# A change to a kernel

A Trainium2 kernel in Tile. Each change is traced through the code before it is run; then its result is given, and at the end why.

## The inputs

From the reference program:

~~~python
D_MODEL = 1024
BATCH = 1
SEQ = 512
DEPTH = 2
N_A_LAYERS = DEPTH // 2
N_B_LAYERS = DEPTH - N_A_LAYERS
SSM_EXPAND = 2
D_INNER = SSM_EXPAND * D_MODEL
SSM_HEAD_DIM = 64
SSM_HEADS = D_INNER // SSM_HEAD_DIM
SSM_GROUPS = 4
SSM_HEADS_PER_GROUP = SSM_HEADS // SSM_GROUPS
SSM_STATE = 128
SSM_CONV = 4
SSM_CHUNK = 128
SSM_CONV_DIM = D_INNER + 2 * SSM_GROUPS * SSM_STATE
SSM_IN_DIM = D_INNER + SSM_CONV_DIM + SSM_HEADS
ATT_HEAD_DIM = 64
ATT_HEADS = D_MODEL // (2 * ATT_HEAD_DIM)
ATT_V_DIM = 2 * ATT_HEAD_DIM
ATT_BLOCK = 128
K_DIM = ATT_HEADS * 2 * ATT_HEAD_DIM
V_TOTAL = ATT_HEADS * ATT_V_DIM
NUM_BUCKETS = 32
MAX_DISTANCE = 128
FFN_DIM = 256 * ((8 * D_MODEL // 3 + 255) // 256)
FFN_CONV = 3
EPS = 1e-6
kernel_name = 'yoco_mamba2_diffattn_convffn'
_drawn_inputs = setup_inputs
def setup_inputs(seed: int = 0) -> dict:
    key = jax.random.key(seed)
    ks = jax.random.split(key, 32)
    f32 = jnp.float32
    def nrm(k, shape, scale):
        return jax.random.normal(k, shape, f32) * scale
    def gain(k, shape):
        return 1.0 + 0.02 * jax.random.normal(k, shape, f32)
    na, nb = N_A_LAYERS, N_B_LAYERS
    dt = jnp.exp(jax.random.uniform(ks[6], (na, SSM_HEADS), f32)
                 * (math.log(0.1) - math.log(0.001)) + math.log(0.001))
    return {
        'x': nrm(ks[0], (BATCH, SEQ, D_MODEL), 1.0),
        'ssm_ln_g': gain(ks[1], (na, D_MODEL)),
        'ssm_in_w': nrm(ks[2], (na, D_MODEL, SSM_IN_DIM), D_MODEL ** -0.5),
        'ssm_conv_w': nrm(ks[3], (na, SSM_CONV, SSM_CONV_DIM), SSM_CONV ** -0.5),
        'ssm_conv_b': nrm(ks[4], (na, SSM_CONV_DIM), 0.02),
        'ssm_dt_bias': dt + jnp.log(-jnp.expm1(-dt)),
        'ssm_a_log': jnp.log(jax.random.uniform(ks[7], (na, SSM_HEADS), f32, 1.0, 16.0)),
        'ssm_d': gain(ks[8], (na, SSM_HEADS)),
        'ssm_norm_g': gain(ks[9], (na, D_INNER)),
        'ssm_out_w': nrm(ks[10], (na, D_INNER, D_MODEL), D_INNER ** -0.5),
        'kv_ln_g': gain(ks[11], (D_MODEL,)),
        'kv_w': nrm(ks[12], (D_MODEL, K_DIM + V_TOTAL), D_MODEL ** -0.5),
        'k_norm_g': gain(ks[13], (ATT_HEAD_DIM,)),
        'rel_bias': nrm(ks[14], (NUM_BUCKETS, ATT_HEADS), 0.5),
        'attn_ln_g': gain(ks[15], (nb, D_MODEL)),
        'q_w': nrm(ks[16], (nb, D_MODEL, K_DIM), D_MODEL ** -0.5),
        'q_norm_g': gain(ks[17], (nb, ATT_HEAD_DIM)),
        'lam_vecs': nrm(ks[18], (nb, 4, ATT_HEAD_DIM), 0.1),
        'subln_g': gain(ks[19], (nb, ATT_V_DIM)),
        'attn_out_w': nrm(ks[20], (nb, V_TOTAL, D_MODEL), V_TOTAL ** -0.5),
        'ffn_ln_g': gain(ks[21], (DEPTH, D_MODEL)),
        'ffn_up_w': nrm(ks[22], (DEPTH, D_MODEL, 2 * FFN_DIM), D_MODEL ** -0.5),
        'ffn_conv_w': nrm(ks[23], (DEPTH, FFN_CONV, 2 * FFN_DIM), FFN_CONV ** -0.5),
        'ffn_conv_b': nrm(ks[24], (DEPTH, 2 * FFN_DIM), 0.02),
        'ffn_down_w': nrm(ks[25], (DEPTH, FFN_DIM, D_MODEL), FFN_DIM ** -0.5),
    }
def setup_inputs(seed=0):
    import zlib
    import numpy as np
    out = dict(_drawn_inputs(seed))
    spreads = {}
    factors = {'ssm_d': 4.766,
     'ssm_norm_g': 3.038,
     'kv_ln_g': 4.692,
     'k_norm_g': 6.891,
     'attn_ln_g': 6.936,
     'q_norm_g': 6.978,
     'subln_g': 7.109,
     'ffn_ln_g': 3.266,
     'ffn_conv_b': 3.279}
    for name, (base, spread) in spreads.items():
        noise = np.random.default_rng([zlib.crc32(name.encode()), seed]).standard_normal(out[name].shape)
        drawn = base * np.exp(spread * noise) if base else spread * noise
        out[name] = jnp.asarray(drawn.astype(out[name].dtype))
    for name, factor in factors.items():
        out[name] = (out[name] * factor).astype(out[name].dtype)
    return out
~~~

## The kernel

This version passes the check below. Parts that the changes do not touch are left out, as marked.

~~~python
import math
from contextlib import ExitStack, nullcontext
import numpy as np
import concourse.bass as bass
from concourse import mybir
from concourse._compat import with_exitstack
F32 = mybir.dt.float32
F32R = mybir.dt.float32r
I32 = mybir.dt.int32
AF = mybir.ActivationFunctionType
ALU = mybir.AluOpType
AX = mybir.AxisListType
PSUM = bass.MemoryType.PSUM
DRAM = bass.MemoryType.DRAM
P = 128
T = 512
D = 1024
KB = D // P
NT = T // P
DI = 2048
NG = 4
NH = 32
HPG = 8
CONV_DIM = 3072
FFN = 2816
# ... lines 26 to 32 stand in the diff
LAM_INIT = 0.8 - 0.6 * math.exp(-0.3 * 1)
NBIAS = 640
@with_exitstack
def trunk_kernel(ctx: ExitStack, tc, x, ssm_ln_g, ssm_in_w, ssm_conv_w, ssm_conv_b, ssm_dt_bias,
                 ssm_a_log, ssm_d, ssm_norm_g, ssm_out_w, kv_ln_g, kv_w, k_norm_g, rel_bias,
                 attn_ln_g, q_w, q_norm_g, lam_vecs, subln_g, attn_out_w, ffn_ln_g, ffn_up_w,
                 ffn_conv_w, ffn_conv_b, ffn_down_w, out):
    nc = tc.nc
    act, dve, pool, pe, sync = nc.scalar, nc.vector, nc.gpsimd, nc.tensor, nc.sync
    cp = ctx.enter_context(tc.tile_pool(name="consts", bufs=1, side="right"))
    rp = ctx.enter_context(tc.tile_pool(name="residual", bufs=1, side="right"))
    wrp = ctx.enter_context(tc.tile_pool(name="raw", bufs=3, side="right"))
    gp = ctx.enter_context(tc.tile_pool(name="stream", bufs=1))
    wp = ctx.enter_context(tc.tile_pool(name="weights", bufs=3))
    pp = ctx.enter_context(tc.tile_pool(name="psum", bufs=4, space=PSUM))
    dp = ctx.enter_context(tc.tile_pool(name="scratch", bufs=1, space=DRAM))
    def mm_bank(name):
        return pp.tile([P, T], F32, tag="mm", name=name)
    def aux_bank(name):
        return pp.tile([P, T], F32, tag="aux", name=name)
    def w_cols(w, k0, nk, c0, ncol):
        return w[k0 * P:(k0 + nk) * P, c0:c0 + ncol].rearrange("(k p) c -> p k c", p=P), nk, ncol
    in_w, out_w = ssm_in_w[0], ssm_out_w[0]
    plan = []
    plan.append(("dt", *w_cols(in_w, 0, KB, DI + CONV_DIM, NH)))
    def in_chunk(col_block):
        return ("in%d" % col_block, *w_cols(in_w, 0, KB, col_block * P, P))
    def out_chunks(g):
        for c in range(4):
            plan.append(("out%d_%d" % (g, c), *w_cols(out_w, 4 * g, 4, c * 256, 256)))
    for g in range(NG):
        plan.append(in_chunk(32 + g))
        plan.append(in_chunk(36 + g))
        for b in range(4):
            plan.append(in_chunk(16 + 4 * g + b))
        for b in range(4):
            plan.append(in_chunk(4 * g + b))
        if g:
# ... lines 71 to 89 stand in the diff
            plan.append(("%s_%d" % (key, k), *w_cols(w, k, 2, c0, 512), gcol + k))
    tok_plan("k0", kv_w, 0, 32)
    tok_plan("q0", q_w[0], 0, 40)
    tok_plan("v0", kv_w, D, 32)
    tok_plan("k1", kv_w, 512, 32)
    tok_plan("q1", q_w[0], 512, 40)
    tok_plan("v1", kv_w, D + 512, 32)
    for i in range(2):
        for c in range(4):
            plan.append(("ao%d_%d" % (i, c), *w_cols(attn_out_w[0], 4 * i, 4, c * 256, 256)))
# ... lines 100 to 102 left out
    state = {"next": 0, "use": 0}
    pin = tc.keep_in_program_order
    class Weights:
        def __init__(self, i, behind=None):
            self.key, src, self.nk, self.ncol = plan[i][:4]
            self.gcol = plan[i][4] if len(plan[i]) > 4 else None
            self.n = self.nk * self.ncol
            self.raw = wrp.tile([P, 1024], F32, tag="raw", name="wr_" + self.key)
            if behind is not None:
                pin(act.activation(self.raw[:, 0:1], behind[:, 0:1], AF.Copy))
            sync.dma_start(self.cols(self.raw), src)
        def cols(self, t):
            return t[:, :self.n].rearrange("p (k c) -> p k c", k=self.nk)
        def high(self):
            self.wh = wp.tile([P, 1024], F32R, tag="wh", name="wh_" + self.key)
            self.wl = wp.tile([P, 1024], F32R, tag="wl", name="wl_" + self.key)
            return act.activation(self.wh[:, :self.n], self.raw[:, :self.n], AF.Copy)
        def halves(self):
            self.wh = wp.tile([P, 1024], F32R, tag="wh", name="wh_" + self.key)
            self.wl = wp.tile([P, 1024], F32R, tag="wl", name="wl_" + self.key)
            for i in range(2):
                h = slice(i * self.n // 2, (i + 1) * self.n // 2)
                pin(act.activation(self.wh[:, h], self.raw[:, h], AF.Copy))
        def low(self, eng=dve):
            ready.append((self.key, self.cols(self.wh), self.cols(self.wl)))
            return eng.tensor_tensor(out=self.wl[:, :self.n], in0=self.raw[:, :self.n],
                                     in1=self.wh[:, :self.n].bitcast(F32), op=ALU.subtract)
        def split(self):
            if self.gcol is None:
                self.high()
                self.low()
                return
            wh = self.wh = wp.tile([P, 1024], F32R, tag="wh", name="wh_" + self.key)
            wl = self.wl = wp.tile([P, 1024], F32R, tag="wl", name="wl_" + self.key)
            for k in range(self.nk):
                ks = slice(k * self.ncol, (k + 1) * self.ncol)
                g = c2[:, self.gcol + k:self.gcol + k + 1]
                act.activation(wh[:, ks], self.raw[:, ks], AF.Copy, scale=g)
                dve.scalar_tensor_tensor(out=wl[:, ks], in0=self.raw[:, ks], scalar=g,
                                         in1=wh[:, ks].bitcast(F32), op0=ALU.mult, op1=ALU.subtract)
            ready.append((self.key, self.cols(wh), self.cols(wl)))
        def both(self):
            self.w = wp.tile([P, 1024], F32R, tag="wh", name="w_" + self.key)
            wv = self.w[:, :2 * self.n].rearrange("p (k j c) -> p k j c", k=self.nk, j=2)
            pin(act.activation(wv[:, :, 0, :], self.cols(self.raw), AF.Copy))
            pin(dve.tensor_tensor(out=wv[:, :, 1, :], in0=self.cols(self.raw),
                                  in1=wv[:, :, 0, :].bitcast(F32), op=ALU.subtract))
            return wv
    pin = tc.keep_in_program_order
    def emit_chunk():
        i = state["next"]
# ... lines 154 to 160 stand in the diff
    def chunk(key):
        while state["next"] <= state["use"] + AHEAD and state["next"] < len(plan):
            emit_chunk()
        state["use"] += 1
        k, h, l = ready.pop(0)
        assert k == key, (k, key)
        return h, l
    def mm3(ps, wh, wl, xh, xl, start, stop):
        pe.matmul(ps, wh, xh, start=start, stop=False)
        pe.matmul(ps, wh, xl, start=False, stop=False)
        return pe.matmul(ps, wl, xh, start=False, stop=stop).ins
    def mm3_low_last(ps, wh, wl, xh, xl):
        pe.matmul(ps, wh, xh, start=True, stop=False)
        pe.matmul(ps, wl, xh, start=False, stop=False)
        pe.matmul(ps, wh, xl, start=False, stop=True)
# ... lines 176 to 186 left out
    g1 = cp.tile([P, KB], F32, name="g1")
    rs = cp.tile([P, NT], F32, name="rs")
    xTt = rp.tile([P, KB, T], F32, name="xT")
    xT = [xTt[:, k, :] for k in range(KB)]
    xgh = [gp.tile([P, T], F32R, name="xgh%d" % k) for k in range(KB)]
    xgl = [gp.tile([P, T], F32R, name="xgl%d" % k) for k in range(KB)]
# ... lines 193 to 198 left out
    bp = ctx.enter_context(tc.tile_pool(name="between", bufs=1, side="right"))
# ... lines 200 to 202 left out
    def param(dst, src, n):
        ps = aux_bank("pst")
        pe.transpose(ps[:, :n], src, ident[:n, :n])
        act.activation(dst, ps[:, :n], AF.Copy)
    def rsqrt(v, pl, name, shape, n):
# ... lines 208 to 214 left out
        for _ in range(3):
            dve.tensor_tensor(out=t, in0=v, in1=v, op=ALU.mult)
            dve.scalar_tensor_tensor(out=t, in0=t, scalar=-0.5, in1=m, op0=ALU.mult, op1=ALU.mult)
            last = dve.scalar_tensor_tensor(out=v, in0=t, scalar=1.5, in1=v, op0=ALU.add, op1=ALU.mult)
        return last.ins
    with tc.tile_pool(name="ph0", bufs=1) as p0:
        xt = [p0.tile([P, D], F32, name="xt%d" % b) for b in range(NT)]
        st0 = p0.tile([KB, P], F32, name="st0")
        st1 = p0.tile([120, P], F32, name="st1")
# ... lines 224 to 236 left out
        warm = aux_bank("warm")
        for _ in range(9):
            pin(pe.matmul(warm[:, :P], ones, ones, start=True, stop=True))
        sq = p0.tile([P, D], F32, name="xsq")
        def square(b):
            pin(act.activation(sq, xt[b], AF.Square, accum_out=rs[:, b:b + 1]))
        banks = {}
        order = (0, 2, 4, 6, 1, 3, 5, 7), (0, 2, 1, 3, 4, 6, 5, 7)
        def part(j, k):
            return banks[j, k // 2][:, (k % 2) * H:(k % 2 + 1) * H]
        def cols(j):
# ... lines 248 to 252 left out
        def low(j, k):
# ... lines 254 to 295 left out
        (wh, wl) = (c0.cols(c0.wh), c0.cols(c0.wl))
# ... lines 297 to 378 left out
        ps_b1 = mm_bank("ps_in36")
        (wh, wl) = (c1_.cols(c1_.wh), c1_.cols(c1_.wl))
        for k in range(KB):
            pin(pe.matmul(ps_b1, wh[:, k, :], xgh[k], start=k == 0, stop=False))
            pin(pe.matmul(ps_b1, wh[:, k, :], xgl[k], start=False, stop=False))
            b1_end = pin(pe.matmul(ps_b1, wl[:, k, :], xgh[k], start=False, stop=k == KB - 1))
        state["rs"] = rsqrt(rs, p0, "x", [P, NT], D)
        ps = aux_bank("pst")
# ... lines 387 to 395 left out
    def params_b():
# ... lines 397 to 404 left out
        dve.tensor_tensor(out=nlam[:, 1:2], in0=le[:, 1:2], in1=le[:, 0:1], op=ALU.subtract)
        dve.tensor_scalar(out=nlam[:, 1:2], in0=nlam[:, 1:2], scalar1=-LAM_INIT, scalar2=None, op0=ALU.add)
    def scaled(k, gcol):
        if gcol is None:
            act.activation(xgh[k], xT[k], AF.Copy)
            dve.tensor_tensor(out=xgl[k], in0=xT[k], in1=xgh[k].bitcast(F32), op=ALU.subtract)
            return
        g = c2[:, gcol + k:gcol + k + 1]
        act.activation(xgh[k], xT[k], AF.Copy, scale=g)
        dve.scalar_tensor_tensor(out=xgl[k], in0=xT[k], scalar=g, in1=xgh[k].bitcast(F32),
                                 op0=ALU.mult, op1=ALU.subtract)
    def rsqrt_act(v, pl, name, shape, n):
# ... lines 417 to 420 left out
        act.activation(v, v, AF.Exp, scale=-0.5)
# ... lines 422 to 424 left out
    def token_rsqrt(acc, pl, name, n):
        ps = aux_bank("tr_" + name)
        for b in range(NT):
            pe.transpose(ps[:, b * P:(b + 1) * P], acc[:, b * P:(b + 1) * P], ident)
# ... lines 429 to 432 left out
    def along_tokens(r, name):
        ps = aux_bank("al_" + name)
# ... lines 435 to 440 left out
    def lead_in(main, fill, num):
        left = True
        while left:
            next(main)
            for _ in range(num):
                left = left and next(fill, run) is not run
# ... lines 447 to 451 left out
                owed -= den
                next(fill, None)
        run(fill)
    def chain(*gens):
        for g in gens:
            yield from g
    class Norm:
        def __init__(self, pl, name):
            self.pl, self.name = pl, name
            self.acc = pl.tile([P, T], F32, tag="nacc", name="nacc_" + name)
        def add(self, k):
            if k == 0:
                act.activation(self.acc, xT[k], AF.Square)
                return
            sq = self.pl.tile([P, T], F32, tag="nsq", name="nsq_%s%d" % (self.name, k), bufs=2)
            act.activation(sq, xT[k], AF.Square)
            (dve if k == KB - 1 else pool).tensor_tensor(out=self.acc, in0=self.acc, in1=sq, op=ALU.add)
        def row(self, col):
            ps = along_tokens(col, "n" + self.name)
            r = self.pl.tile([P, T], F32, tag="nr", name="nr_" + self.name)
            act.activation(r, ps, AF.Copy)
            return r
        def col(self):
            return token_rsqrt(self.acc, self.pl, "n" + self.name, D)
    def add_to_stream(k, ps, gcol, norm):
        dve.tensor_tensor(out=xT[k], in0=ps, in1=xT[k], op=ALU.add)
        if norm is not None:
            scaled(k, gcol)
            norm.add(k)
    with tc.tile_pool(name="ssm_y", bufs=1) as yp, tc.tile_pool(name="ssm", bufs=1) as sp:
        def in_block(key):
            wh, wl = chunk(key)
            if key in ("in32", "in36"):
                return ps_b0 if key == "in32" else ps_b1
            ps = mm_bank("ps_" + key)
            for k in range(KB):
                state["last"] = mm3(ps, wh[:, k, :], wl[:, k, :], xgh[k], xgl[k], k == 0, k == KB - 1)
            return ps
        def conv_block(j, key, dst):
# ... lines 491 to 495 left out
            act.activation(tmp, u, AF.Identity, bias=c1[:, 96 + j:97 + j], scale=w(3))
# ... lines 497 to 501 left out
        with tc.issue_after(b1_end.ins):
            act.activation(rr[0], along_tokens(rs, "x"), AF.Copy)
        dtT = sp.tile([P, T], F32, tag="ctmp", name="dtT", bufs=2)[:2 * NH, :]
        act.activation(dtT, ps_dt[:2 * NH, :], AF.Copy)
        ps = aux_bank("ps_dtt")
# ... lines 507 to 512 left out
        s_, s2, po, A = [early[:, i * P:(i + 1) * P] for i in range(4)]
# ... lines 514 to 521 left out
        act.activation(s_, po, AF.Exp, scale=-1.0)
        dve.tensor_scalar(out=po, in0=s_, scalar1=2.0, scalar2=None, op0=ALU.add)
        dve.reciprocal(po, po)
        dve.tensor_tensor(out=s_, in0=s_, in1=po, op=ALU.mult)
        dve.tensor_tensor(out=s2, in0=s_, in1=s_, op=ALU.mult)
# ... lines 527 to 529 left out
        dve.scalar_tensor_tensor(out=po, in0=po, scalar=1.0, in1=s_, op0=ALU.add, op1=ALU.mult)
# ... lines 531 to 536 left out
        ps = aux_bank("ps_dec")
# ... lines 538 to 552 left out
        ps = aux_bank("ps_cum")
# ... lines 554 to 562 left out
        class Chunk:
# ... lines 564 to 650 left out
            def outputs(self):
                g, c, cs = self.g, self.c, self.cs
                ps = self.y
                for b in range(4):
                    x_ = self.xs[:, b, cs]
# ... lines 656 to 659 left out
        def out_proj(g, yh, yl, norm):
            for c in range(4):
                wh, wl = chunk("out%d_%d" % (g, c))
# ... lines 663 to 678 left out
        def z_steps(g, zs):
            for b in range(4):
                wh, wl = chunk("in%d" % (4 * g + b))
# ... lines 682 to 711 left out
        def woven(cs, g, zs):
# ... lines 713 to 723 left out
            with tc.manual_schedule(engines={mybir.EngineType.PE}):
                behind = 5 if g == 1 else 0
# ... lines 726 to 728 left out
        def normed(g, xs, rt):
            with tc.issue_after(state["last"]):
                r = along_tokens(rt, "g%d" % g)
            yh, yl = [], []
            for b in range(4):
                h = yp.tile([P, T], F32R, tag="yh", name="yh%d_%d" % (g, b), bufs=5)
                l = yp.tile([P, T], F32R, tag="yl", name="yl%d_%d" % (g, b), bufs=5)
                dve.scalar_tensor_tensor(out=xs[b], in0=xs[b], scalar=c2[:, 4 * g + b:4 * g + b + 1],
                                         in1=r, op0=ALU.mult, op1=ALU.mult)
                act.activation(h, xs[b], AF.Copy)
                dve.tensor_tensor(out=l, in0=xs[b], in1=h.bitcast(F32), op=ALU.subtract)
                yh.append(h)
                yl.append(l)
# ... lines 742 to 744 left out
        for g in range(NG):
# ... lines 746 to 767 left out
            acc = None
            for b in range(4):
                dve.tensor_tensor(out=xs[b], in0=xs[b], in1=zs[b], op=ALU.mult)
                sq = sp.tile([P, T], F32, tag="gsq", name="gsq%d_%d" % (g, b), bufs=2)
                act.activation(sq, xs[b], AF.Square)
                if b == 0:
                    acc = sq
                else:
                    a2 = sp.tile([P, T], F32, tag="gacc", name="gacc%d_%d" % (g, b), bufs=2)
                    (pool if b == 1 and g else dve).tensor_tensor(out=a2, in0=acc, in1=sq, op=ALU.add)
                    acc = a2
            factor = lambda: token_rsqrt(acc, sp, "g%d" % g, 512)
# ... lines 780 to 782 left out
            elif g < NG - 1:
# ... lines 784 to 795 left out
    def ffn(l, norm, bp, gnext, nnext):
        with tc.tile_pool(name="ffn_h%d" % l, bufs=1) as hp, tc.tile_pool(name="ffn%d" % l, bufs=1) as fp:
            rr = []
            def products(j, p, c=None):
                key = "%s%d_%d" % ("gu"[j], l, p)
                wh, wl = chunk(key)
                ps = mm_bank("ps_" + key)
                for k in range(KB):
                    last = mm3(ps, wh[:, k, :], wl[:, k, :], xgh[k], xgl[k], k == 0, k == KB - 1)
                    if c is not None and k == KB - 2:
                        with tc.issue_after(last):
                            rr.append(norm.row(c))
                return ps
            def taps(j, p, ps):
                key = "%s%d_%d" % ("gu"[j], l, p)
# ... lines 811 to 817 stand in the diff
                act.activation(v, u, AF.Identity, bias=col(3), scale=col(2))
                for s in range(1, 3):
                    dve.scalar_tensor_tensor(out=v[:, s:], in0=u[:, :T - s], scalar=col(2 - s),
                                             in1=v[:, s:], op0=ALU.mult, op1=ALU.add)
                return v
            if nnext is None:
                xr = fp.tile([P, NT, D], F32, name="xr")
            def residual(j):
                for b in range(2 * j, 2 * j + 2):
                    for c in range(2):
                        pt = aux_bank("xr%d_%d" % (b, c))
                        for m in range(4):
# ... lines 830 to 871 stand in the diff
                    sh = hp.tile([P, 7, 256], F32R, tag="sh", name="sh%d" % p, bufs=4)
                    sl = hp.tile([P, 7, 256], F32R, tag="sl", name="sl%d" % p, bufs=4)
                    sides.append((sh, sl, h))
                    parts = [(slice(0, 1), h[:, 0:1, :])]
                else:
# ... lines 877 to 883 stand in the diff
                    act.activation(sh[:, o], v, AF.Copy)
                    dve.tensor_tensor(out=sl[:, o], in0=v, in1=sh[:, o].bitcast(F32), op=ALU.subtract)
            def down_tokens(p0, n, sides, last):
                nq = n // 2
                side = {"1": 0, "2": 1, "4": 2, "5": 3, "6": 4, "7": 5, "3": 6}
                def products(m, bs, qs, pss, first=True, end=True, cols=slice(0, 512)):
                    for low in range(2):
                        for b in bs:
                            for q in qs:
                                h, w = (t[:, side[m], b * P:(b + 1) * P] for t in sides[q][:2])
                                if low:
                                    pe.matmul(pss[b], h, ws[q][1][:, cols], start=False, stop=end and q == qs[-1])
                                    continue
                                pe.matmul(pss[b], h, ws[q][0][:, cols], start=first and q == qs[0], stop=False)
                                pe.matmul(pss[b], w, ws[q][0][:, cols], start=False, stop=False)
                def add(t, v, op=ALU.add):
                    dve.tensor_tensor(out=t, in0=t, in1=v, op=op)
                def to(b, c, n=512):
                    return xr[:, b, c:c + n]
                def store(b, c, eng):
                    eng.dma_start(out[0, b * P:(b + 1) * P, c:c + 256], to(b, c, 256))
                def stores(bs, c):
# ... lines 906 to 917 stand in the diff
                        if not cut:
                            products(m, range(2), qs, pss, q0 == 0, qs[-1] == nq - 1)
                    if cut:
                        products(m, (0,), range(nq), pss)
                    for b in range(2):
                        r = run_sum[:, b, :]
                        if m == "1":
                            add(to(b, 0), pss[b])
                            act.activation(r, pss[b], AF.Copy)
                        elif m == "2":
                            add(to(b, 0), pss[b])
                        elif m == "5":
                            add(to(b, 512), pss[b])
                            add(to(2 + b, 512), pss[b])
                        elif m == "7":
                            seven = pss
                        elif m == "6":
                            add(r, pss[b])
                            add(to(b, 512), r, ALU.subtract)
                            add(r, seven[b])
                            add(to(2 + b, 512), r, ALU.subtract)
                            add(to(2 + b, 0), r)
                        elif m == "3":
                            add(to(b, 512), pss[b])
                        elif not (cut and b):
                            add(to(2 + b, 0), pss[b])
                    if last and m in "263":
                        stores((2, 3) if m == "6" else (0, 1), 0 if m == "2" else 512)
                    if cut:
                        stores((2,), 0)
                        products(m, (1,), range(nq - 1), pss)
                        add(to(3, 0), pss[1])
                        for j in range(2):
                            end = aux_bank("end%d" % j)[:, :256]
# ... lines 952 to 960 stand in the diff
                        ps.append(products(1, p, norm.col()))
                    ga = taps(0, p, ps[0])
                    act.activation(ga, ga, AF.Silu)
# ... lines 964 to 997 stand in the diff
    with tc.tile_pool(name="att_o", bufs=1) as op_, tc.tile_pool(name="att", bufs=1) as ap:
        rts = []
        late = []
        rb = ap.tile([AH, 32], F32, name="rb")
        bd = dp.tile([AH, NBIAS], F32, name="bd")
        pool.dma_start(rb, rel_bias.rearrange("b h -> h b"))
        hb = NBIAS // 2
        for i in range(2):
            bv = ap.tile([AH, hb], F32, tag="p1", name="bv%d" % i, bufs=3)
            if i == 0:
                pool.memset(bv[:, 0:P - 1], NEG)
            for b, a, e in _ranges():
                a, e = max(a - i * hb, 0), min(e - i * hb, hb)
                if a < e:
                    src = rb[:, 0:e - a] if b == 0 else rb[:, b:b + 1].to_broadcast([AH, e - a])
                    pool.tensor_copy(bv[:, a:e], src)
            pool.dma_start(bd[:, i * hb:(i + 1) * hb], bv)
        kT = [ap.tile([P, 4, T], F32, name="kT%d" % i) for i in range(2)]
        qT = [ap.tile([P, 4, T], F32, name="qT%d" % i) for i in range(2)]
        vt = [ap.tile([P, D], F32, name="vt%d" % b) for b in range(NT)]
        def proj(key, evac):
            pss = [mm_bank("ps_%s_%d" % (key, b)) for b in range(NT)]
            for k0 in range(0, KB, 2):
                wh, wl = chunk("%s_%d" % (key, k0))
                for b in range(NT):
                    ts = slice(b * P, (b + 1) * P)
                    for k in range(k0, k0 + 2):
                        st, sp_ = k == 0, k == KB - 1
                        pe.matmul(pss[b], xgh[k][:, ts], wh[:, k - k0, :], start=st, stop=False)
                        pe.matmul(pss[b], xgh[k][:, ts], wl[:, k - k0, :], start=False, stop=False)
                        pe.matmul(pss[b], xgl[k][:, ts], wh[:, k - k0, :], start=False, stop=sp_)
                    if late and late[0][0] == (k0, b):
                        late.pop(0)[1]()
                    if b % 2:
                        if k0 == 0 and b == 3:
                            if not rts:
                                tc.keep_in_program_order(
                                    act.preload_act_table_set("natural_log_exp_and_others"))
                                rts.append(norm_kv.col())
                        if k0 + 2 == KB:
                            for i in (b - 1, b):
                                evac(i, pss[i], rts[0])
                        yield
        def qk(key, dst, gcol, where):
            kn, ss = [], ap.tile([P, NT, 8], F32, tag="qss", name="ss" + key, bufs=2)
            def evac(b, ps, rt):
                t = ap.tile([P, T], F32, tag="kn", name="kn%s_%d" % (key, b), bufs=4)
                s = ap.tile([P, T], F32, tag="ksq", name="ksq%s_%d" % (key, b), bufs=1)
                act.activation(t, ps, AF.Copy, scale=rt[:, b:b + 1])
                act.activation(s, t, AF.Square)
                dve.reduce_sum(ss[:, b, :], s.rearrange("p (a q) -> p a q", a=8), axis=AX.X)
                kn.append(t)
# ... lines 1050 to 1055 left out
            def turned(bs):
                for b in bs:
                    ps = aux_bank("kt%s_%d" % (key, b))
                    for h in range(4):
                        pe.transpose(ps[:, h * P:(h + 1) * P], kn[b][:, h * P:(h + 1) * P], ident)
                    act.activation(dst[:, :, b * P:(b + 1) * P], ps.rearrange("p (h t) -> p h t", h=4),
                                   AF.Copy, scale=c2[:, gcol:gcol + 1])
            for at, bs in zip(where, ((0, 1), (2, 3))):
                late.append((at, lambda bs=bs: turned(bs)))
        def vproj(key, i):
            def evac(b, ps, rt):
                act.activation(vt[b][:, i * 512:(i + 1) * 512], ps, AF.Copy, scale=rt[:, b:b + 1])
# ... lines 1068 to 1070 left out
        class Unit:
            def __init__(self, h, part, st):
                self.h, self.part, self.st = h, part, st
                self.tag = "%d_%d" % (h, part)
# ... lines 1075 to 1077 left out
            def logits(self):
                h, tag, st = self.h, self.tag, self.st
                if self.part == 0:
                    st["tb"] = ap.tile([P, T], F32, tag="tb", name="tb%d" % h, bufs=2)
                    tr = ap.tile([P, T], F32, tag="tr", name="tr%d" % h, bufs=1)
                    sync.dma_start(tr, bass.AP(tensor=bd.tensor, offset=h * NBIAS, ap=[[1, P], [1, T]]))
                    dve.tensor_copy(st["tb"], tr[:, ::-1])
# ... lines 1085 to 1088 left out
                self.p = [ap.tile([P, T], F32, tag="p%d" % m, name="lg%s_%d" % (tag, m), bufs=3)
                          for m in range(2)]
                pss = [aux_bank("lg%s_%d" % (tag, m)) for m in range(2)]
                for j, i in enumerate(self.ii):
                    n = (i + 1) * P
                    c = slice(self.off[j], self.off[j] + n)
                    for m in range(2):
                        rows = slice(64 * m, 64 * (m + 1))
                        pe.matmul(pss[m][:, c], qT[i2][rows, h4, i * P:(i + 1) * P], kT[i2][rows, h4, :n],
                                  start=True, stop=True)
                for j, i in enumerate(self.ii):
                    n = (i + 1) * P
                    c = slice(self.off[j], self.off[j] + n)
                    for m in range(2):
                        dve.tensor_tensor_reduce(self.p[m][:, c], pss[m][:, c],
                                                 st["tb"][:, (3 - i) * P:], 1.0, -3.0e38,
# ... lines 1105 to 1112 left out
            def weigh(self):
# ... lines 1114 to 1119 left out
                for j, i in enumerate(self.ii):
                    c = slice(self.off[j], self.off[j] + (i + 1) * P)
# ... lines 1122 to 1131 left out
            def values(self):
                h = self.h
                if self.part == 0:
                    self.st["ot"] = ap.tile([P, NT, P], F32, tag="ot", name="ot%d" % h, bufs=2)
# ... lines 1136 to 1141 left out
                for j, i in enumerate(self.ii):
                    act.activation(self.st["ot"][:, i, :], ps[:, j * P:(j + 1) * P], AF.Copy,
                                   scale=self.rc[:, j, 0:1])
        def normed_out(h, st):
            ot = st["ot"]
            sq = ap.tile([P, T], F32, tag="ksq", name="osq%d" % h, bufs=1)
# ... lines 1148 to 1164 left out
        def attn_out(i, norm, ms):
            pss, ws = {}, {}
            def part(m, k):
# ... lines 1168 to 1172 left out
                cols = slice(m % 2 * P, (m % 2 + 1) * P)
# ... lines 1174 to 1183 left out
        def last_out(norm):
            w = chunk("ao1_0")
            pss = [mm_bank("ps_ao1_%d" % m) for m in range(2)]
            def part(m, ks):
                for k in ks:
                    cols = slice(m * P, (m + 1) * P)
# ... lines 1190 to 1199 left out
        with tc.manual_schedule(engines={mybir.EngineType.PE}):
# ... lines 1201 to 1205 left out
            for h in range(AH):
                st = {}
# ... lines 1208 to 1294 left out
def kernel(**inputs):
# ... lines 1296 to 1300 left out
    def add(name, a):
        arrays[name] = a
        args.append(nc.dram_tensor(name, a.shape, mybir.dt.from_np(a.dtype), kind="ExternalInput").ap())
    for name in _INS:
        add("in_%s_dram" % name, np.ascontiguousarray(inputs[name]))
    args.append(nc.dram_tensor("out_0_dram", (1, T, D), F32, kind="ExternalOutput").ap())
# ... lines 1307 to 1310 left out
~~~

## The check

Each version is built for the chip and then run in the instruction-level simulator with its race detector on. The run must end, and the outputs must be finite and agree with the reference within bounds. A version can fail by a data race, a semaphore race, a deadlock, NaN or inf, wrong values, a read of memory that it has not written, or a refusal by the build. The simulator fills memory that was never written with NaN and refuses most reads of bytes that still belong to an earlier tile. Tile gives a tile its slot at its first write; tiles of one tag take their slots in the order in which the code first writes them, while other ready work may be reordered; a deadlock over slots is found when the kernel is built. The race detector takes semaphore waits and drains, with what follows from them, as order. Queue order serves between TensorE's matmuls and transposes, except in the row-tile case below; on another engine it does not order a compute instruction's write after an earlier compute instruction's read, whatever the distance. It also counts as data races, when nothing orders them, two engines on one PSUM bank and 32-partition quadrant, reads included; two matmuls from different row tiles of one tiling mode into one bank and quadrant; and two Pool instructions in which different Q7 cores both read or both write the same 16 partitions, the cores being counted from each operand's start partition. A wait on an engine's compute instruction covers its earlier compute instructions. Most reads of SBUF or PSUM bytes last written under another tensor's name are refused, padding included.

## Change 1, to the kernel above

~~~diff
--- before.py
+++ after.py
@@ -26,7 +26,7 @@
 NPAIR = FFN // P
 HALF = 12
 PARTS_D = (0, 8), (8, 16), (16, 22)
-SEVEN = "1257634"
+SEVEN = "1257643", "1257634"
 AH = 8
 EPS = 1e-6
 NEG = -1.0e30
@@ -71,19 +71,14 @@
             out_chunks(g - 1)
     out_chunks(NG - 1)
     def ffn_plan(l):
-        for p0, p1 in PARTS_D if l else ((0, HALF), (HALF, NPAIR)):
+        for p0, p1 in PARTS_D:
             for p in range(p0, p1):
                 plan.append(("g%d_%d" % (l, p), *w_cols(ffn_up_w[l], 0, KB, p * P, P)))
                 plan.append(("u%d_%d" % (l, p), *w_cols(ffn_up_w[l], 0, KB, FFN + p * P, P)))
-            if l == 1:
-                for m in SEVEN:
-                    for q0 in range(0, (p1 - p0) // 2, 2):
-                        plan.append(("s%s_%d_%d" % (m, p0, q0), (m, p0, q0, min(2, (p1 - p0) // 2 - q0))))
-                continue
-            for c in range(4):
-                for k in range(p0, p1, 4):
-                    plan.append(("d%d_%d_%d" % (l, c, k),
-                                 *w_cols(ffn_down_w[l], k, min(4, p1 - k), c * 256, 256)))
+            nq = (p1 - p0) // 2
+            for m in SEVEN[l]:
+                for c in range(0, nq, 2) if l else range(2):
+                    plan.append(("s%d%s_%d_%d" % (l, m, p0, c), (l, m, p0, c, min(2, nq - c) if l else nq)))
     ffn_plan(0)
     def tok_plan(key, w, c0, gcol):
         for k in range(0, KB, 2):
@@ -154,7 +149,7 @@
         if i < len(plan):
             state["next"] = i + 1
             if len(plan[i]) == 2:
-                state["combine"](plan[i][0], *plan[i][1])
+                state["combine"](plan[i][0], *plan[i][1][1:])
                 return
             with tc.issue_after(state["rs"]) if i < 5 else nullcontext():
                 Weights(i).split()
@@ -811,7 +806,7 @@
                 r = rr[0]
                 col = lambda t: cf[l][:, 88 * j + 22 * t + p:88 * j + 22 * t + p + 1]
                 u = fp.tile([P, T], F32, tag="u", name="u" + key, bufs=3)
-                v = fp.tile([P, T], F32, tag="v%d" % j, name="v" + key, bufs=3 if j or nnext is not None else 4)
+                v = fp.tile([P, T], F32, tag="v%d" % j, name="v" + key, bufs=3 if j else 4)
                 if nnext is None and key in ("g1_1", "u1_1"):
                     residual(j)
                 dve.tensor_tensor(out=u, in0=ps, in1=r, op=ALU.mult)
@@ -830,42 +825,52 @@
                             pe.transpose(pt[:, m * P:(m + 1) * P], xT[4 * c + m][:, b * P:(b + 1) * P], ident)
                         act.activation(xr[:, b, c * 512:(c + 1) * 512], pt, AF.Copy)
             raws = {}
-            def source(p0, q0, nq, j, i):
-                src = ffn_down_w[l][(p0 + 2 * q0) * P:(p0 + 2 * q0 + 2 * nq) * P, i * 512:(i + 1) * 512]
+            ncol = 512 if l else 256
+            def source(p0, c, nq, j, i):
+                p0, i = (p0 + 2 * c, i) if l else (p0, 2 * c + i)
+                src = ffn_down_w[l][p0 * P:(p0 + 2 * nq) * P, i * ncol:(i + 1) * ncol]
                 return src.rearrange("(k j p) c -> j p k c", j=2, p=P)[j]
             def view(t, nq):
-                return t[:, :nq * 512].rearrange("p (k c) -> p k c", k=nq)
-            def plus(t, p0, q0, nq, j, i):
-                pool.dma_start(view(t, nq), source(p0, q0, nq, j, i), accum_op=ALU.add)
+                return t[:, :nq * ncol].rearrange("p (k c) -> p k c", k=nq)
+            def plus(t, p0, c, nq, j, i):
+                pool.dma_start(view(t, nq), source(p0, c, nq, j, i), accum_op=ALU.add)
             def ahead(p0, n, behind):
-                for k, j, i in ("z", 0, 0), ("x", 0, 1), ("y", 1, 1):
-                    for q0 in range(0, n // 2, 2):
-                        c, nq = q0 // 2, min(2, n // 2 - q0)
-                        pool.tensor_copy(raws[k][c][:, 0:1], behind[:, 0:1])
-                        sync.dma_start(view(raws[k][c], nq), source(p0, q0, nq, j, i))
-            def combine(key, m, p0, q0, nq):
-                c, n = q0 // 2, nq * 512
-                if m == "2":
+                for k, j, i in (("z", 0, 0), ("x", 0, 1), ("y", 1, 1)) if l else (("x", 0, 0), ("z", 0, 1)):
+                    for c in range(0, n // 2, 2) if l else range(2):
+                        nq = min(2, n // 2 - c) if l else n // 2
+                        t = raws[k][c // 2 if l else c]
+                        pool.tensor_copy(t[:, 0:1], behind[:, 0:1])
+                        sync.dma_start(view(t, nq), source(p0, c, nq, j, i))
+                        if k == "z" and not l:
+                            plus(t, p0, c, nq, 1, 1)
+            def combine(key, m, p0, c, nq):
+                n = nq * ncol
+                if m == "2" or (m == "4" and not l):
                     t = wrp.tile([P, 1024], F32, tag="raw", name="wr_" + key)
-                    sync.dma_start(view(t, nq), source(p0, q0, nq, 1, 0))
+                    sync.dma_start(view(t, nq), source(p0, c, nq, 1, 0 if l or m == "2" else 1))
+                elif l:
+                    t = raws["x" if m == "7" else "y" if m == "3" else "z"][c // 2]
+                    if m == "7":
+                        dve.tensor_tensor(out=t[:, :n], in0=t[:, :n], in1=raws["y"][c // 2][:, :n], op=ALU.add)
                 else:
-                    t = raws["x" if m == "7" else "y" if m == "3" else "z"][c]
-                    if m == "7":
-                        dve.tensor_tensor(out=t[:, :n], in0=t[:, :n], in1=raws["y"][c][:, :n], op=ALU.add)
+                    t = raws["x" if m in "17" else "z"][c]
                 wh = wp.tile([P, 1024], F32R, tag="wh", name="wh_" + key)
                 wl = wp.tile([P, 1024], F32R, tag="wl", name="wl_" + key)
                 act.activation(wh[:, :n], t[:, :n], AF.Copy)
                 dve.tensor_tensor(out=wl[:, :n], in0=t[:, :n], in1=wh[:, :n].bitcast(F32), op=ALU.subtract)
                 ready.append((key, view(wh, nq), view(wl, nq)))
-                if m in "156":
-                    plus(t, p0, q0, nq, *{"1": (0, 1), "5": (1, 1), "6": (1, 0)}[m])
+                more = ({"1": (0, 1), "5": (1, 1), "6": (1, 0)} if l else {"1": (0, 1), "5": (0, 0), "6": (1, 0)}).get(m)
+                if more:
+                    plus(t, p0, c, nq, *more)
+            state["combine"] = combine
+            raws["z"] = [fp.tile([P, 1024], F32, name="wz%d_%d" % (l, c)) for c in range(2)]
             if nnext is None:
-                raws["z"] = [fp.tile([P, 1024], F32, name="wz%d" % c) for c in range(2)]
                 for i, k in enumerate("xy"):
                     raws[k] = [xTt[:, 4 * i + 2 * c:4 * i + 2 * c + 2, :].rearrange("p k t -> p (k t)")
                                for c in range(2)]
-                state["combine"] = combine
-                run_sum = fp.tile([P, 2, T], F32, name="run_sum")
+            else:
+                raws["x"] = [fp.tile([P, 1024], F32, name="wx%d_%d" % (l, c)) for c in range(2)]
+            run_sum = fp.tile([P, 2, T], F32, name="run_sum%d" % l)
             def operands(p, ga, sides):
                 h = ga.rearrange("p (i t) -> p i t", i=2)
                 if p % 2 == 0:
@@ -877,7 +882,9 @@
                     sh, sl, e = sides[-1]
                     s = fp.tile([P, 4, 256], F32, tag="sums", name="sums%d" % p, bufs=1)
                     for o, a, b, op in ((0, e[:, 1], h[:, 1], ALU.subtract), (1, s[:, 0], e[:, 0], ALU.subtract),
-                                        (2, e[:, 0], e[:, 1], ALU.subtract), (3, h[:, 0], s[:, 1], ALU.add)):
+                                        (2, e[:, 0], e[:, 1], ALU.subtract), (3, h[:, 0], s[:, 1], ALU.add)) if l else (
+                                       (0, e[:, 1], e[:, 0], ALU.subtract), (1, h[:, 1], s[:, 0], ALU.subtract),
+                                       (2, e[:, 1], h[:, 1], ALU.subtract), (3, h[:, 0], s[:, 1], ALU.subtract)):
                         dve.tensor_tensor(out=s[:, o], in0=a, in1=b, op=op)
                     parts = [(slice(3, 7), s), (slice(1, 3), h)]
                 for o, v in parts:
@@ -906,12 +913,12 @@
                     for b in bs:
                         for j in range(2):
                             store(b, c + 256 * j, sync if j else act)
-                for m in SEVEN:
+                for m in SEVEN[1]:
                     pss = [(aux_bank if m in "273" else mm_bank)("ps_s%s_%d_%d" % (m, p0, b)) for b in range(2)]
                     cut = last and m == "4"
                     ws = {}
                     for q0 in range(0, nq, 2):
-                        wh, wl = chunk("s%s_%d_%d" % (m, p0, q0))
+                        wh, wl = chunk("s1%s_%d_%d" % (m, p0, q0))
                         qs = range(q0, min(nq, q0 + 2))
                         for q in qs:
                             ws[q] = wh[:, q - q0, :], wl[:, q - q0, :]
@@ -952,9 +959,60 @@
                             products(m, (1,), [nq - 1], {1: end}, cols=slice(256 * j, 256 * (j + 1)))
                             add(to(3, 256 * j, 256), end)
                             store(3, 256 * j, act if j else sync)
-            for p0, p1 in PARTS_D if nnext is None else ((0, HALF), (HALF, NPAIR)):
-                last = p1 == NPAIR
-                hh, hl, sides = [], [], []
+            def down_features(p0, n, sides, last):
+                nq = n // 2
+                side = {"1": 0, "2": 1, "3": 2, "5": 3, "6": 4, "7": 5, "4": 6}
+                halves = lambda ps: ps.rearrange("p (a t) -> p a t", a=2)
+                def add(c, i, h, v, op=ALU.add):
+                    x_ = xTt[:, 4 * c + 2 * i:4 * c + 2 * i + 2, h * 256:(h + 1) * 256]
+                    dve.tensor_tensor(out=x_, in0=x_, in1=v, op=op)
+                def ended(c, i):
+                    if last:
+                        for k in range(4 * c + 2 * i, 4 * c + 2 * i + 2):
+                            scaled(k, gnext)
+                            nnext.add(k)
+                seven = [None] * 2
+                for m in SEVEN[0]:
+                    for c in range(2):
+                        wh, wl = chunk("s0%s_%d_%d" % (m, p0, c))
+                        ps = (aux_bank if m in "274" else mm_bank)("ps_s%s_%d_%d" % (m, p0, c))
+                        v = halves(ps)
+                        for b in range(2):
+                            for low in range(2):
+                                for q in range(nq):
+                                    h, w = (t[:, side[m], :] for t in sides[q][:2])
+                                    cols = slice(b * P, (b + 1) * P)
+                                    if low:
+                                        pe.matmul(v[:, b], wl[:, q, cols], h, start=False, stop=q == nq - 1)
+                                        continue
+                                    pe.matmul(v[:, b], wh[:, q, cols], h, start=q == 0, stop=False)
+                                    pe.matmul(v[:, b], wh[:, q, cols], w, start=False, stop=False)
+                        rs_ = run_sum[:, c, :]
+                        r = halves(rs_)
+                        if m == "1":
+                            add(c, 0, 0, v)
+                            act.activation(rs_, ps, AF.Copy, scale=-1.0)
+                        elif m == "2":
+                            add(c, 0, 0, v)
+                        elif m == "5":
+                            add(c, 0, 1, v, ALU.subtract)
+                            add(c, 1, 1, v)
+                        elif m == "7":
+                            seven[c] = ps
+                        elif m == "6":
+                            dve.tensor_tensor(out=rs_, in0=rs_, in1=ps, op=ALU.add)
+                            add(c, 0, 1, r, ALU.subtract)
+                            dve.tensor_tensor(out=rs_, in0=rs_, in1=seven[c], op=ALU.add)
+                            add(c, 1, 1, r)
+                            add(c, 1, 0, r)
+                        elif m == "4":
+                            add(c, 1, 0, v)
+                            ended(c, 1)
+                        else:
+                            add(c, 0, 1, v)
+                            ended(c, 0)
+            for p0, p1 in PARTS_D:
+                sides = []
                 for p in range(p0, p1):
                     ps = [products(0, p)]
                     if not rr:
@@ -964,34 +1022,11 @@
                     if len(ps) == 1:
                         ps.append(products(1, p))
                     up = taps(1, p, ps[1])
-                    if nnext is None:
-                        dve.tensor_tensor(out=ga, in0=ga, in1=up, op=ALU.mult)
-                        operands(p, ga, sides)
-                        if p == p0 + 2:
-                            ahead(p0, p1 - p0, ga)
-                        continue
-                    h = hp.tile([P, T], F32R, tag="hh", name="hh%d_%d" % (l, p), bufs=HALF + 1)
-                    w = hp.tile([P, T], F32R, tag="hl", name="hl%d_%d" % (l, p), bufs=HALF + 1)
                     dve.tensor_tensor(out=ga, in0=ga, in1=up, op=ALU.mult)
-                    act.activation(h, ga, AF.Copy)
-                    dve.tensor_tensor(out=w, in0=ga, in1=h.bitcast(F32), op=ALU.subtract)
-                    hh.append(h)
-                    hl.append(w)
-                n = p1 - p0
-                if nnext is None:
-                    down_tokens(p0, n, sides, last)
-                    continue
-                for c in range(4):
-                    pss = [mm_bank("ps_d%d_%d_%d" % (l, p0, 2 * c + i)) for i in range(2)]
-                    for k0 in range(0, n, 4):
-                        wh, wl = chunk("d%d_%d_%d" % (l, c, p0 + k0))
-                        for i in range(2):
-                            for k in range(k0, min(n, k0 + 4)):
-                                mm3(pss[i], wh[:, k - k0, i * P:(i + 1) * P],
-                                    wl[:, k - k0, i * P:(i + 1) * P], hh[k], hl[k], k == 0, k == n - 1)
-                    for i in range(2):
-                        m = 2 * c + i
-                        add_to_stream(m, pss[i], gnext, nnext if last else None)
+                    operands(p, ga, sides)
+                    if p == p0 + 2:
+                        ahead(p0, p1 - p0, ga)
+                (down_tokens if nnext is None else down_features)(p0, p1 - p0, sides, p1 == NPAIR)
     norm_kv = Norm(bp, "kv")
     ffn(0, norm, bp, None, norm_kv)
     norm1 = Norm(bp, "f1")
~~~

### Trace

1. The hunks in order.
   - `SEVEN` becomes a pair: `"1257643"` for layer 0, `"1257634"` for layer 1.
   - `ffn_plan`: both layers use `PARTS_D`. Layer 0 gets entries `s0<m>_<p0>_<c>` for c = 0, 1, with nq = 4, 4, 3. The layer-0 `d...` chunks vanish.
   - `emit_chunk`: the combine call drops the leading `l`.
   - `taps`: tag `v0` has 4 buffers in both layers.
   - `source`, `view`, `plus`, `ahead`, `combine`: column width is 256 in layer 0, with new buffers `wx`, `wz` and `run_sum0`.
   - `operands`: layer 0 gets other sums.
   - `down_tokens`: `SEVEN[1]` and keys starting `s1`.
   - New `down_features` works on `xTt`, tags `mm` and `aux`, `scaled` and `nnext.add`.
   - The loop over parts is unified; `hh`, `hl` and the layer-0 use of `add_to_stream` go.

2. Plan and keys. A layer-0 entry is `("s01_0_0", (0, "1", 0, 0, 4))`, of length 2, so `*plan[i][1][1:]` passes (m, p0, c, nq) to `combine(key, m, p0, c, nq)`. The reader asks for `"s0%s_%d_%d" % (m, p0, c)`, with m outside and c inside, as in the plan. Layer 1 asks for `"s1%s_%d_%d"` with q0 in steps of 2, again as planned. For n = 6, nq is 3 and the second entry has min(2, 1) = 1. Keys agree.

3. Weight contents in layer 0. Let W(j,i) be the block with row parity j and column half i, and Aij its transpose in 1-based indices. `ahead` loads x = W(0,0) = A11 and z = W(0,1), then `plus(t, p0, c, nq, 1, 1)` makes z = A21+A22.
   - m = 1 uses x = A11, then adds (0,1), so x = A11+A21.
   - m = 2 loads (1,0) = A12.
   - m = 5 uses z = A21+A22, then adds (0,0).
   - m = 7 uses x = A11+A21.
   - m = 6 uses z = A11+A21+A22, then adds (1,0).
   - m = 4 loads (1,1) = A22.
   - m = 3 uses z = the sum of all four.

   The layer-0 `more` has no entry for 2, 7, 4 or 3.

4. Activation operands. Even p gives e = (B11, B12), odd p gives h = (B21, B22). The sums are s0 = B12−B11, s1 = B22−s0, s2 = B12−B22, s3 = B21−s1. They go to slots 3 to 6, with B11 in slot 0 and B21, B22 in slots 1 and 2. `side` maps 5, 6, 7, 4 to slots 3, 4, 5, 6 and 3 to slot 2, as wanted.

5. Are the sums right? With T1 = s0 and T2 = s1, Winograd's scheme with the second row of A negated gives:
   - C11 = P1+P2
   - C12 = P1−P6−P5+P3
   - C22 = −P1+P6+P7+P5
   - C21 = −P1+P6+P7+P4

   The code sets `rs_` = −P1, subtracts P5 from (0,1) and adds it to (1,1). At m = 6 it makes −P1+P6 and subtracts that from (0,1), then adds P7 and adds the result to (1,1) and (1,0). m = 4 adds P4 to (1,0), and m = 3 adds P3 to (0,1). All four blocks agree, so the arithmetic closes.

6. PSUM. One bank holds two groups, b = 0 in columns 0 to 255 and b = 1 in 256 to 511. Group 0 ends before group 1 starts. The Trainium skill (PSUM page) says a first matmul clears the bits of its whole bank and quadrants but not the data; group 0 has no further accumulating matmul, so nothing is lost. The aux tag takes 2, 7 and 4, two banks each out of four. The pair held by `seven` is read at m = 6, before the reused banks are needed beyond it. This closes.

7. Space. Relative to the old layer 0, `sh` and `sl` take 2·4·7168 = 57344 bytes per partition against 2·13·2048 = 53248. `wx` and `wz` add 16384, `run_sum0` 4096, `sums` 4096 and the extra `v0` buffer 2048. Layer 1, which built before, carries the same `sh`, `sl`, `sums` and run sum, with 8192 of `wz` and 16384 of `xr`, so the layer-0 pool is 8192 smaller than that. The full total needs pools in left-out lines and cannot be formed.

8. First accesses of the new raw buffers. `pool.tensor_copy(t[:, 0:1], behind[:, 0:1])` writes a column of `wx0_0`, then the load fills 1024 elements (768 in the last part), and only then does `plus` accumulate. nq limits every later view to the filled range. `rs_` is first written whole by the m = 1 activation. These close.

9. Norm accumulation. The old code went through `m = 2 * c + i` in order 0 to 7 with `add_to_stream(m, ..., nnext if last else None)`. Now `ended` does `for k in range(4 * c + 2 * i, 4 * c + 2 * i + 2): scaled(k, gnext); nnext.add(k)`. In which order do the k come in the last part? `SEVEN[0]` ends in "43", and m = 4 calls `ended(c, 1)`:
   - m = 4, c = 0: k = 2, 3
   - m = 4, c = 1: k = 6, 7
   - m = 3, c = 0: k = 0, 1
   - m = 3, c = 1: k = 4, 5

   So k = 2 comes first.

10. What does `add(2)` do? `Norm.add` is printed in full and unchanged: `if k == 0: act.activation(self.acc, xT[k], AF.Square); return`. For k = 2 it squares into `sq` and runs `pool.tensor_tensor(out=self.acc, in0=self.acc, in1=sq, op=ALU.add)`. `nnext` is `norm_kv = Norm(bp, "kv")`, built on the line just before `ffn(0, norm, bp, None, norm_kv)`. Its constructor only calls `pl.tile(...)` for `nacc_kv` and writes nothing. Does anything else write that tile first? The only writer is `add`, and in parts 0 and 1 `last` is false, so `ended` does nothing. The Pool add at k = 2 is therefore the first access and reads `in0=self.acc` unwritten. The bytes are either never written or left by another `nacc` tile.

11. Could a later write repair it or reordering move it? The k = 0 square overwrites acc after k = 2, 3, 6, 7. It is a later write of the same tile, so it stays behind those accesses in dependency order. It also drops four of the eight squares, which would leave wrong values even if the read were tolerated.

12. Weighing. The certain fault on every schedule is the Pool add of k = 2 into `nacc_kv` before any write of it. The lost squares come after it, at k = 0. The algebra, keys and PSUM use hold. The forecast is a refused read of unwritten or foreign bytes in the layer-0 down projection's last part.

Verdict before the run: it reads memory that it has not written, or goes out of bounds (chance of passing: 3 in 100).

### Result

The version read memory that it had not written, or went out of bounds.

~~~text
RuntimeError: Attempt to read data for sbuf tensor nacc_kv_3666 (id: 483) accessed memory that's potentially conflicting with
  - nacc_f0_476 (line 456, id: 64)
~~~

## Trying a fix

Step 10 found this fault. The refused tensor `nacc_kv` is `self.acc` of `norm_kv`, and `nacc_f0` is the earlier tile of tag `nacc` whose bytes remain. The repair makes k = 2 the initialising square and lets k = 0 accumulate, which also keeps the squares step 11 counts as lost.

~~~diff
--- before.py
+++ after.py
@@ -455,6 +455,6 @@
             self.pl, self.name = pl, name
             self.acc = pl.tile([P, T], F32, tag="nacc", name="nacc_" + name)
-        def add(self, k):
-            if k == 0:
+        def add(self, k, first=0):
+            if k == first:
                 act.activation(self.acc, xT[k], AF.Square)
                 return
@@ -971,5 +971,5 @@
                         for k in range(4 * c + 2 * i, 4 * c + 2 * i + 2):
                             scaled(k, gnext)
-                            nnext.add(k)
+                            nnext.add(k, 2)
                 seven = [None] * 2
                 for m in SEVEN[0]:
~~~

The k = 2 square now writes all of `nacc_kv` first, and the other seven blocks, k = 0 included, are each added once. Other callers keep the default of 0. The patch allocates no new tag or buffer; only the summation order changes, and Pool makes the last addition. The products and block sums agree when recounted, so the remaining risk is a fault in later or left-out code that the refusal hid. Chance of passing: 88 in 100.

The patched version passed the check.

The run confirms that a first square at k = 2 and a sum over all eight blocks remove the refusal and give values within bounds; it did not test the two edits separately, and the patched version was not run on a chip. It cures the fault. It gives up nothing of the change, but the literal 2 must follow `SEVEN[0]`, and `dve` now makes the third of the seven additions, k = 7, not the last. The printed lines show no other place to mend.

## Why change 1 failed

The deciding rule is the check's: most reads of bytes last written under another tile's name are refused, and this one was. A tile that is only allocated owns no written bytes, so the first access to an accumulator must be a write. Before the change `m = 2 * c + i` met k = 0 first, which suited the test `if k == 0` in `Norm.add`.

By the code a chip would be harmed too (not run): the k = 0 square overwrites the sum and loses the squares of k = 2, 3, 6 and 7.

The trace in hindsight. Steps 9 and 10 decided it: the order of k, then the `k == 0` test. The result settles the doubt left in step 10, "never written or left by another `nacc` tile": it was another tile's. The second fault, in step 11, is absent from the patched version, where k = 0 adds to the sum. The pass also bears out the algebra of steps 3 to 5. Step 7 left its space total open because of left-out lines; the build got past it, since the message comes from a read.

To carry over. When a change reorders the calls that feed an accumulator, check whether initialization is tied to a particular index or to the first call, and which index now comes first.
